# A change to a kernel

A Trainium2 kernel in raw Bass. Each change is traced through the code before it is run; then its result is given, and at the end why.

## The inputs

From the reference program:

~~~python
D_MODEL = 1024
BATCH = 1
SEQ = 1024
DEPTH = 2
D_A = D_MODEL
CONV_W = 3
D_B = D_MODEL
DH_B = 128
G_B = D_B // DH_B
CHUNK = 128
D_C = D_MODEL
DH_C = 64
H_C = D_C // DH_C
QBLK = 128
IN_AB = 4 * D_A + 3 * D_B
IN_C = 4 * D_C
N_EVEN = (DEPTH + 1) // 2
N_ODD = DEPTH // 2
EPS = 1e-6
kernel_name = "hybrid_conv_sgmlp_stickbreak_adaln"
_drawn_inputs = setup_inputs
def setup_inputs(seed: int = 0) -> dict:
    key = jax.random.key(seed)
    ks = jax.random.split(key, 16)
    def nrm(k, shape, scale):
        return jax.random.normal(k, shape, jnp.float32) * scale
    return {
        "x": nrm(ks[0], (BATCH, SEQ, D_MODEL), 1.0),
        "c": nrm(ks[1], (BATCH, D_MODEL), 1.0),
        "ln_g": 1.0 + nrm(ks[2], (DEPTH, D_MODEL), 0.1),
        "ada_w": nrm(ks[3], (DEPTH, D_MODEL, 3 * D_MODEL), D_MODEL ** -0.5),
        "ada_b": nrm(ks[4], (DEPTH, 3 * D_MODEL), 0.1),
        "w_in_ab": nrm(ks[5], (N_EVEN, D_MODEL, IN_AB), D_MODEL ** -0.5),
        "conv_w": nrm(ks[6], (N_EVEN, CONV_W, D_A), CONV_W ** -0.5),
        "sg_norm": 1.0 + nrm(ks[7], (N_EVEN, G_B, DH_B), 0.1),
        "sg_w": nrm(ks[8], (N_EVEN, G_B, CHUNK, CHUNK), CHUNK ** -0.5),
        "sg_b": 1.0 + nrm(ks[9], (N_EVEN, G_B, CHUNK), 0.1),
        "w_out_ab": nrm(ks[10], (N_EVEN, D_A + D_B, D_MODEL), (D_A + D_B) ** -0.5),
        "w_in_c": nrm(ks[11], (N_ODD, D_MODEL, IN_C), D_MODEL ** -0.5),
        "q_norm": 1.0 + nrm(ks[12], (N_ODD, DH_C), 0.1),
        "k_norm": 1.0 + nrm(ks[13], (N_ODD, DH_C), 0.1),
        "w_out_c": nrm(ks[14], (N_ODD, D_C, D_MODEL), D_C ** -0.5),
    }
def setup_inputs(seed=0):
    import zlib
    import numpy as np
    out = dict(_drawn_inputs(seed))
    spreads = {}
    factors = {'q_norm': 5.259, 'k_norm': 4.702}
    for name, (base, spread) in spreads.items():
        noise = np.random.default_rng([zlib.crc32(name.encode()), seed]).standard_normal(out[name].shape)
        drawn = base * np.exp(spread * noise) if base else spread * noise
        out[name] = __import__('jax').numpy.asarray(drawn.astype(out[name].dtype))
    for name, factor in factors.items():
        out[name] = (out[name] * factor).astype(out[name].dtype)
    return out
~~~

## The kernel

This version passes the check below. Parts that the changes do not touch are left out, as marked.

~~~python
from contextlib import ExitStack
import concourse.bass as bass
from concourse import mybir
F32 = mybir.dt.float32
F32R = mybir.dt.float32r
U32 = mybir.dt.uint32
ALU = mybir.AluOpType
ACT = mybir.ActivationFunctionType
AX_X = mybir.AxisListType.X
P = 128
SIGN = 0x80000000
MASKED = -2.0 ** 20
LN_EXP_SET = "natural_log_exp_and_others"
SILU_SET = "silu_and_others"
class Lin:
    def __init__(self, base, turn=0, coef=0):
        self.base, self.turn, self.coef = base, turn, coef
    def __add__(self, n):
        return Lin(self.base + n, self.turn, self.coef)
    def __sub__(self, n):
        return self + -n
    def __mul__(self, n):
        return Lin(self.base * n, self.turn, self.coef * n)
    def half(self):
        assert self.coef % 2 == 0
        return Lin(self.base // 2, self.turn, self.coef // 2)
    @property
    def v(self):
        return self.turn * self.coef + self.base if self.coef else self.base
    @property
    def positive(self):
        return self.base > 0
def hybrid_trunk(nc, x, c, ln_g, ada_w, ada_b, w_in_ab, conv_w, sg_norm, sg_w, sg_b,
                 w_out_ab, w_in_c, q_norm, k_norm, w_out_c, out):
    _, T, D = x.shape
    HT = T // 2
    NB = D // P
    NC = T // P
    CONV_W = conv_w.shape[1]
    G = sg_w.shape[1]
    DH = q_norm.shape[1]
    NP = D // (2 * DH)
    EPS = 1e-6
    NADA = 2 * 3 * NB
    NADA0 = 2 * NB
    assert T == 1024 and D == 1024 and DH == 64 and G == NB
    U_A = 0
    U_A2 = U_A + 4 * NB
    U_B = U_A2 + NB
    U_B2 = U_B + 3 * G
    U_C = U_B2 + NB
    U_D = U_C + 4 * NP
    U_LAST = U_D + NB
    N_A = NC
    N_A2 = N_A + 4 * NB
    N_B = N_A2 + NB
    N_B2 = N_B + 3 * G
    N_C = N_B2 + NB
    C_FILLS = 7
    N_D = N_C + C_FILLS * NP
    STEPS = 24
    chains = [(head, half) for head in range(2) for half in range(2)]
    steps = []
    for ci, (head, half) in enumerate(chains):
        last_block = 4 * half + 3
        for j in range(last_block, -1, -1):
            steps.append(dict(chain=ci, head=head, half=half, j=j, c0=max(0, P * j - HT * half),
                              diagonal=j >= 4 * half, first=j == last_block, last=j == 0))
    assert len(steps) == STEPS
    with ExitStack() as ctx:
        def sb(name, shape, dt=F32):
            return ctx.enter_context(nc.sbuf_tensor(name, shape, dt))
        def sem(name):
            return ctx.enter_context(nc.semaphore(name))
        def dram(name, shape):
            return nc.dram_tensor(name, shape, F32, kind="Internal").ap()
        xd0, xd1, xd2 = (dram(f"x_t{i}", [NB, P, T]) for i in range(3))
        yd = dram("y_t", [NP, P, T])
        with ExitStack() as start:
            xn, x_raw, start_R2, _, _, ada_acc, sq_sum = (
                start.enter_context(nc.sbuf_tensor(name, shape, F32)) for name, shape in (
# ... lines 82 to 91 left out
        QP = 6 * T
        Q, K, KL = ([[R2[:, par * QP + (3 * head + part) * T:par * QP + (3 * head + part + 1) * T]
                      for head in range(2)] for par in range(2)] for part in range(3))
        V = [R2[:, 12 * T + par * 2 * T:12 * T + (par + 1) * 2 * T].rearrange(
            "p (j h d) -> p j h d", j=NC, h=2) for par in range(2)]
# ... lines 97 to 104 left out
        FA = sb("FA", [P, 8 * T + 8])
# ... lines 106 to 114 left out
        WT = FA[:, 6 * T + 4:7 * T + 4].rearrange("p (g t) -> p g t", g=G)
# ... lines 116 to 138 left out
        C_C, C_LN, C_ADA = 0, NB, 3 * NB
        C_CONV = C_ADA + NADA
        C_SGN = C_CONV + CONV_W * NB
        C_QN = C_SGN + G
        C_KN = C_QN + 1
        NPRM = C_KN + 1
# ... lines 145 to 152 left out
        def bank(name):
            return ctx.enter_context(nc.psum_tensor(name, [P, HT], F32))
        PB = [bank("P0"), bank("P1")]
        ZB = [bank("Z0"), bank("Z1")]
        CB = [bank("C0"), bank("C1")]
        OB = [bank("O0"), bank("O1")]
        MB = OB[0]
# ... lines 160 to 171 left out
        consts, fr_ready = sem("consts"), sem("fr_ready")
        ce, xn_ready, xn_ready_p = sem("ce"), sem("xn_ready"), sem("xn_ready_p")
        sq_ready, sq_added, sum_done, rs_ready = (sem(n) for n in ("sq_ready", "sq_added", "sum_done", "rs_ready"))
        ht_ready, hh_ready = sem("ht_ready"), sem("hh_ready")
        hl_ready = [sem("hl_even"), sem("hl_odd")]
        x_saved = sem("x_saved")
        y_hi, y_lo = sem("y_hi"), sem("y_lo")
        xa_in = [sem(f"xa_in{s}") for s in range(2)]
        xa_out = [sem(f"xa_out{s}") for s in range(2)]
        sgw_in, sgw_masked, sgw_tr, wt_ready = sem("sgw_in"), sem("sgw_masked"), sem("sgw_tr"), sem("wt_ready")
        v_turned, ssq_ready, rv_ready, vn_ready = sem("v_turned"), sem("ssq_ready"), sem("rv_ready"), sem("vn_ready")
        sg_filled, sg_out = sem("sg_filled"), sem("sg_out")
        x1_in = [sem(f"x1_in{s}") for s in range(2)]
        y_prod, conv_step, gate_step, vn_step = sem("y_prod"), sem("conv_step"), sem("gate_step"), sem("vn_step")
        start_step, rms_ln, k_zeroed = sem("start_step"), sem("rms_ln"), sem("k_zeroed")
        gz_exp, e_exp, sp_free = (sem(n) for n in ("gz_exp", "e_exp", "sp_free"))
        o_sum, const_step, sgb_in = sem("o_sum"), sem("const_step"), sem("sgb_in")
        qk_sq, qk_rs, qk_n = sem("qk_sq"), sem("qk_rs"), sem("qk_n")
        q_hi, q_lo, k_hi, k_lo, v_hi = (sem(n) for n in ("q_hi", "q_lo", "k_hi", "k_lo", "v_hi"))
        gz_ln, gz_sig, gz_ready = sem("gz_ln"), sem("gz_sig"), sem("gz_ready")
        z_filled, z_copied, e_neg, e_ln = sem("z_filled"), sem("z_copied"), sem("e_neg"), sem("e_ln")
        sp_ready, sp_hi, sp_lo = sem("sp_ready"), sem("sp_hi"), sem("sp_lo")
        u_done, arg_ready, w_ready = sem("u_done"), sem("arg_ready"), sem("w_ready")
        p_hi, p_lo, pv_done = sem("p_hi"), sem("p_lo"), sem("pv_done")
        o_shifted, y_ready = sem("o_shifted"), sem("y_ready")
        y_saved = sem("y_saved")
        YS = NP - 2
        ys_in = [sem(f"ys_in{k}") for k in range(YS)]
        xo_in = [sem(f"xo_in{j}") for j in range(NB)]
        y7_hi, y7_lo = sem("y7_hi"), sem("y7_lo")
        d_filled, d_out = sem("d_filled"), sem("d_out")
        t_filled = sem("t_filled")
        t_out = [sem(f"t_out{s}") for s in range(2)]
        stored = sem("stored")
        HALF = [slice(0, HT), slice(HT, T)]
        ROWS = [slice(0, DH), slice(DH, P)]
        SUMS_AT, TURN_AT, SPLIT_AT = (8, 11, 14, 17), (20, 23), (4, 10, 16, 21)
        PRM_AT = 3
        XN_DVE = 5
        LOWERS = sum(not s["last"] for s in steps)
        def the_step(a):
            return steps[a % STEPS]
        def upto(b, a):
            return b * STEPS + (a + 1)
        def lowers_upto(b, a):
            return (b + a // STEPS) * LOWERS + sum(not s["last"] for s in steps[:a % STEPS + 1])
        def par_of(par, a):
            return 1 - par if 0 <= a < STEPS else par
        def slots(end):
            return range(STEPS + OUT_FROM) if end == STEPS else range(STEPS)
        OUT_FROM = 3
        out_parts = [(half, k, kind) for half in range(2) for k in range(NP - 1) for kind in range(3)]
        OUT_THIRD = len(out_parts) // 3
        OUT_SPLIT = {0: (0, 1), 1: (2, 3), 2: (4, 5), 3: (6,)}
        def cols(w, at, n=P):
            return w[:, bass.ds(at, n)].rearrange("(k p) n -> p k n", p=P)
        W_AB, W_C, W_OC = w_in_ab[0], w_in_c[0], w_out_c[0]
        W_OA, W_OB = w_out_ab[0, 0:D, :], w_out_ab[0, D:2 * D, :]
        A_B, A_C, A_X, A_Z, B_U, B_V, B_Z = (D * i for i in range(7))
        block = ctx.enter_context(nc.Block())
        @block.sync
        def _(sp):
            def load_unit(u, w, at):
                src = cols(w, at if isinstance(at, int) else sp.snap(at))
                slot = u.base % 2
                sp.wait_ge(w_hi, (u - 1).v)
                sp.wait_ge(w_lo, (u - 1).v)
                sp.dma_start(raw[:, slot], src).then_inc(raw_in[slot], 16)
            AHEAD = 3
            arrived = x_in + ada_in0
            for n in range(len(arrived)):
                if n >= AHEAD:
                    sp.wait_ge(arrived[n - AHEAD], 16)
                if n < NC // 2:
                    src = x[0, 2 * n * P:(2 * n + 2) * P, :].rearrange("(c t) n -> t c n", t=P)
                    sp.dma_start(x_raw[:, 2 * n:2 * n + 2, :], src).then_inc(x_in[n], 16)
                else:
                    k = n - NC // 2
                    sp.dma_start(ada_raw[:, k], ada_w[0, k * P:(k + 1) * P, 0:2 * D]).then_inc(ada_in0[k], 16)
            for m, w_at in enumerate((A_C, A_X)):
                sp.dma_start(raw[:, m], cols(W_AB, w_at)).then_inc(raw_in[m], 16)
            for a in range(2):
                for k, w_at in enumerate((A_C, A_X, A_Z, A_B)):
                    if a or k >= 2:
                        load_unit(Lin(U_A + 4 * a + k), W_AB, a * P + w_at)
            with sp.Fori(2, NB // 2 + 1) as i:
                for a in range(2):
                    for k, w_at in enumerate((A_C, A_X, A_Z, A_B)):
                        load_unit(Lin(U_A - 8 + 4 * a + k, i, 8), W_AB, i * (2 * P) + (w_at + (a - 2) * P))
            def load_pairs(u0, w):
                with sp.Fori(0, NB // 2) as i:
                    for a in range(2):
                        load_unit(Lin(u0 + a, i, 2), w, i * (2 * P) + a * P)
            load_pairs(U_A2, W_OA)
            with sp.Fori(0, G // 2) as i:
                for a in range(6):
                    w_at = (B_V, B_U, B_Z)[a % 3]
                    load_unit(Lin(U_B + a, i, 6), W_AB, i * (2 * P) + (w_at + (a // 3) * P))
            load_pairs(U_B2, W_OB)
            with sp.Fori(0, NP) as i:
                for a in range(4):
                    load_unit(Lin(U_C + a, i, 4), W_C, i * P + a * D)
            for j in range(4):
                load_unit(Lin(U_D + j), W_OC, j * P)
            for half in range(2):
                sp.wait_ge(filled[half], N_C + (NP - 1) * C_FILLS + 6)
            sp.wait_ge(y_saved, 16 * (NB + YS))
            for k in range(YS):
                sp.dma_start(y_in[:, k], yd[k]).then_inc(ys_in[k], 16)
            sp.wait_ge(pv_done, (NP - 1) * STEPS)
            for j in range(NB):
                sp.dma_start(xo[j], xd2[j]).then_inc(xo_in[j], 16)
            for j in range(4, NB):
                load_unit(Lin(U_D + j), W_OC, j * P)
            sp.wait_ge(w_hi, U_LAST - 1)
            sp.wait_ge(w_lo, U_LAST - 1)
            sp.dma_start(raw[:, 0], W_OC[(NP - 1) * P:NP * P, :].rearrange("p (j n) -> p j n", n=P)
                         ).then_inc(raw_in[0], 16)
            for ch in range(NC):
# ... lines 291 to 295 left out
        def _(pe):
            mm, turn = nc.tensor.matmul, nc.tensor.transpose
            def products(half, slot, H, L, ks, split_by=None, split_base=0):
                h, acc = HALF[half], PB[half][:]
                for k in ks:
                    if split_by is not None:
                        pe.wait_ge(split_by, split_base + k + 1)
                    mm(acc, wH[:, slot, k], H[:, k, h], start=k == 0, stop=False)
                    mm(acc, wH[:, slot, k], L[:, k, h], start=False, stop=False)
                    last = mm(acc, wL[:, slot, k], H[:, k, h], start=False, stop=k == NB - 1)
                return last
            def wait_split(u):
                pe.wait_ge(w_hi, (u + 1).v)
                pe.wait_ge(w_lo, (u + 1).v)
            def unit(u, n, H, L, split_by=None, split_base=0):
                wait_split(u)
                for half in range(2):
                    pe.wait_ge(emptied[half], n.v)
                    products(half, u.base % 2, H, L, range(NB), split_by, split_base).then_inc(filled[half], 1)
            def first_unit(u, n, H, L, hi_there, lo_there):
                wait_split(u)
                slot = u.base % 2
                for k in range(NB):
                    hi_there(k)
                    for half in range(2):
                        if k == 0:
                            pe.wait_ge(emptied[half], n.v)
                        h, acc = HALF[half], PB[half][:]
                        mm(acc, wH[:, slot, k], H[:, k, h], start=k == 0, stop=False)
                        mm(acc, wL[:, slot, k], H[:, k, h], start=False, stop=False)
                for k in range(NB):
                    lo_there(k)
                    for half in range(2):
                        last = mm(PB[half][:], wH[:, slot, k], L[:, k, HALF[half]], start=False, stop=k == NB - 1)
                        if k == NB - 1:
                            last.then_inc(filled[half], 1)
            def h_hi_there(layer):
                return lambda k: pe.wait_ge(hh_ready, NB * layer + k + 1)
            def h_lo_there(layer):
                return lambda k: pe.wait_ge(hl_ready[k % 2], NB // 2 * layer + k // 2 + 1)
            def y_hi_there(base):
                return lambda k: pe.wait_ge(y_hi, base + 2 * (k + 1))
            def y_lo_there(base):
                return lambda k: pe.wait_ge(y_lo, base + 2 * (k + 1))
            def ada_columns(done, src, dst):
                pe.wait_ge(*done)
                for m in range(src.shape[1] // P):
                    last = mm(dst(m), src[:, m * P:(m + 1) * P], ones[:, 0:1], start=True, stop=True)
                last.then_inc(ada_done, 1)
            def channel_sums(layer, k, first=False, last=False):
                for half in range(2):
                    pe.wait_ge(sq_ready, (k * 2 + (2 * NB * layer + half + 1)).v)
                    mm(CB[half][:], ones[:], sums_in[:, half], start=first, stop=last).then_inc(sum_done, 1)
            pe.wait_ge(consts, 1)
            for ch in range(NC):
# ... lines 351 to 365 left out
            def conv_units(i, streamed):
                for a in range(2):
                    for k in range(4):
                        u, n = Lin(U_A + 4 * a + k, i, 8), Lin(N_A + 4 * a + k, i, 8)
                        if streamed and not (a or k):
                            first_unit(u, n, hH, hL, h_hi_there(0), h_lo_there(0))
                        else:
                            unit(u, n, hH, hL)
                ada_columns((ada_used, Lin(NB, i, NB).v), ada_sum,
                            lambda m: MB[:, bass.ds(Lin(NADA0 + m, i, NB).v, 1)])
            conv_units(0, True)
            with pe.Fori(1, NB // 2) as i:
                conv_units(i, False)
            first_unit(Lin(U_A2), Lin(N_A2), yH, yL, y_hi_there(0), y_lo_there(0))
            unit(Lin(U_A2 + 1), Lin(N_A2 + 1), yH, yL)
            with pe.Fori(1, NB // 2) as i:
                for a in range(2):
                    unit(Lin(U_A2 + a, i, 2), Lin(N_A2 + a, i, 2), yH, yL)
# ... lines 384 to 388 left out
            pe.wait_ge(wt_ready, 2)
            with pe.Fori(0, G // 2) as i:
                for a in range(2):
                    u, n = Lin(U_B + 3 * a, i, 6), Lin(N_B + 3 * a, i, 6)
# ... lines 393 to 404 left out
                    for half in range(2):
                        for q in range(4):
                            ch = 4 * half + q
                            last = mm(CB[half][:, q * P:(q + 1) * P], vn[:, ch, :], WT[:, bass.ds(g.v, 1), :],
                                      start=True, stop=True)
                        last.then_inc(sg_filled, 1)
            first_unit(Lin(U_B2), Lin(N_B2), yH, yL, y_hi_there(2 * NB), y_lo_there(2 * NB))
            unit(Lin(U_B2 + 1), Lin(N_B2 + 1), yH, yL)
            with pe.Fori(1, NB // 2) as i:
                for a in range(2):
                    unit(Lin(U_B2 + a, i, 2), Lin(N_B2 + a, i, 2), yH, yL)
            for half in range(2):
                pe.wait_ge(sq_added, 2 * (NB - 3) + half + 1)
                mm(CB[half][:], ones[:], sq_sum[:, half], start=True, stop=False)
            channel_sums(1, Lin(NB - 1), last=True)
            def part(p, hu, third):
                kind, half = hu // 2, hu % 2
                if third == 0:
                    if half == 0:
                        wait_split(p * 4 + (U_C + kind))
                    pe.wait_ge(emptied[half], (p * C_FILLS + (N_C + (0, 1, 3, 5)[kind])).v)
                last = products(half, kind % 2, hH, hL, ((0, 1, 2), (3, 4, 5), (6, 7))[third])
                if third == 2:
                    last.then_inc(filled[half], 1)
            def norm_sum(p, which, half):
                pe.wait_ge(emptied[half], (p * C_FILLS + (N_C + (2, 4)[which])).v)
                pe.wait_ge(qk_sq, (p * 4 + (2 * which + half + 1)).v)
                mm(PB[half][:], pair_ones[:], sums_in[:, half], start=True, stop=True).then_inc(filled[half], 1)
            def turn_v(p, half):
                pe.wait_ge(emptied[half], (p * C_FILLS + (N_C + 6)).v)
                for q in range(4):
                    ch = 4 * half + q
                    last = turn(PB[half][:, q * P:(q + 1) * P], qr[:, ch * P:(ch + 1) * P], ident[:])
                last.then_inc(filled[half], 1)
            def scores(b, par, a):
# ... lines 440 to 443 left out
                if upto(b, a - 2).positive:
                    pe.wait_ge(z_copied, upto(b, a - 2).v)
                keys = slice(s["j"] * P, (s["j"] + 1) * P)
                qs = slice(s["half"] * HT + s["c0"], (s["half"] + 1) * HT)
                o = ZB[a % 2][:, s["c0"]:HT]
                q, k, kl = (x[par][s["head"]] for x in (Q, K, KL))
                mm(o, k[:, keys], q[:, qs], start=True, stop=False)
                if s["diagonal"]:
                    mm(ZB[a % 2][:, s["c0"]:s["c0"] + P], ident_r[:], mask_r[:], start=False, stop=False,
                       skip_group_check=True)
                mm(o, kl[:, keys], q[:, qs], start=False, stop=True).then_inc(z_filled, 1)
            def suffix(b, a, upper):
                s = the_step(a)
                if upper:
                    pe.wait_ge(sp_lo, upto(b, a).v)
                else:
                    pe.wait_ge(arg_ready, upto(b, a).v)
                o, w = CB[s["chain"] % 2][:, s["c0"]:HT], U_r if upper else Uc_r
                mm(o, w[:], spH[:, a % 2, s["c0"]:HT], start=upper and s["first"], stop=False, skip_group_check=True)
                mm(o, w[:], spL[:, a % 2, s["c0"]:HT], start=False, stop=upper and s["last"],
                   skip_group_check=True).then_inc(u_done if upper else sp_free, 1)
            def weighted_v(b, par, a):
                s, own = the_step(a), b + a // STEPS
                if a % STEPS == 0:
                    for half in range(2):
                        pe.wait_ge(emptied[half], (own * C_FILLS + (N_C + C_FILLS)).v)
                if s["first"] and (own * 4 + (s["chain"] - 1)).positive:
                    pe.wait_ge(o_sum, (own * 4 + (s["chain"] - 1)).v)
                pe.wait_ge(p_lo, upto(b, a).v)
                o, w = OB[s["chain"] % 2][:, s["c0"]:HT], V[par][:, s["j"], s["head"], :]
                mm(o, w, pH[:, s["c0"]:HT], start=s["first"], stop=False, skip_group_check=True)
                mm(o, w, pL[:, s["c0"]:HT], start=False, stop=s["last"],
                   skip_group_check=True).then_inc(pv_done, 1)
            parts = [(hu, third) for hu in range(8) for third in range(3)]
            def out_part(d):
                j, third = divmod(d, 3)
                slot = (U_D + j) % 2
                if third == 0:
                    wait_split(Lin(U_D + j))
                for half, k, kind in out_parts[third * OUT_THIRD:(third + 1) * OUT_THIRD]:
                    if k == 0 and kind == 0:
                        pe.wait_ge(emptied[half], N_D + j)
                    if j == 0 and half == 0:
                        pe.wait_ge(hh_ready, 2 * NB + k + 1)
                        pe.wait_ge(hl_ready[k % 2], NB + k // 2 + 1)
                    w, r = ((wH, hH), (wH, hL), (wL, hH))[kind]
                    last = mm(PB[half][:], w[:, slot, k], r[:, k, HALF[half]], start=k == 0 and kind == 0,
                              stop=k == NP - 2 and kind == 2)
                    if k == NP - 2 and kind == 2:
                        last.then_inc(filled[half], 1)
            def pair(p, par, first, end):
                b = p - 1
                if first == STEPS:
                    first_unit(Lin(U_C), Lin(N_C), hH, hL, h_hi_there(1), h_lo_there(1))
                for t in slots(end):
                    if first <= t - 2 < end:
                        weighted_v(b, par_of(par, t - 2), t - 2)
                    if first <= t < end:
                        suffix(b, t, True)
                    if first <= t + 3 < end:
                        scores(b, par_of(par, t + 3), t + 3)
                    if end == STEPS and t >= OUT_FROM:
                        out_part(t - OUT_FROM)
                    if end > STEPS:
                        for hu, third in parts[2 * t:2 * t + 2] if t < 2 else parts[t + 2:t + 3]:
                            if hu >= 2 or first < STEPS:
                                part(p, hu, third)
                        if t in SUMS_AT:
                            norm_sum(p, *divmod(SUMS_AT.index(t), 2))
                        if t in TURN_AT:
                            turn_v(p, TURN_AT.index(t))
                    if first <= t < end and not the_step(t)["last"]:
                        suffix(b, t, False)
            pe.wait_ge(k_zeroed, 1)
            pair(Lin(0), 0, STEPS, 2 * STEPS)
            pair(Lin(1), 1, 0, 2 * STEPS)
            with pe.Fori(0, NP // 2 - 1) as i:
                pair(Lin(2, i, 2), 0, -STEPS, 2 * STEPS)
                pair(Lin(3, i, 2), 1, -STEPS, 2 * STEPS)
            pair(Lin(NP), 0, -STEPS, STEPS)
            D_BANKS = PB + CB
            wait_split(Lin(U_LAST))
            def last_rows(half, j):
                n = half * NB + j
                if n < 2:
                    pe.wait_ge(emptied[n], N_D + NB)
                if n >= 4:
                    pe.wait_ge(d_out, n - 3)
                h, acc = HALF[half], D_BANKS[n % 4][:]
                mm(acc, wH[:, 0, j], hH[:, NP - 1, h], start=True, stop=False)
                mm(acc, wH[:, 0, j], hL[:, NP - 1, h], start=False, stop=False)
                mm(acc, wL[:, 0, j], hH[:, NP - 1, h], start=False, stop=True).then_inc(d_filled, 1)
            def turn_chunk(ch):
                for s in range(2):
                    if ch:
                        pe.wait_ge(t_out[s], ch)
                    for q in range(4):
                        j = 4 * s + q
                        pe.wait_ge(d_out, (ch // 4) * NB + j + 1)
                        last = turn(ZB[s][:, q * P:(q + 1) * P], xo[j][:, ch * P:(ch + 1) * P], ident[:])
                    last.then_inc(t_filled, 1)
            for half in range(2):
                pe.wait_ge(y7_lo, half + 1)
                for j in range(NB):
                    last_rows(half, j)
                    if half == 1 and j % 2:
                        turn_chunk(j // 2)
            for ch in range(NC // 2, NC):
                turn_chunk(ch)
        @block.scalar
        def _(act):
            f = nc.scalar.activation
            def copy(o, i):
                return nc.scalar.activation(o, i, ACT.Copy)
            def split_hi(u):
                slot = u.base % 2
                act.wait_ge(raw_in[slot], (u.half() * 16 + 16).v)
                copy(wH[:, slot], raw[:, slot]).then_inc(w_hi, 1)
            def unit_done(n):
                act.wait_ge(filled[1], (n + 1).v)
            nc.scalar.preload_act_table_set(LN_EXP_SET)
            for ch in range(NC):
                act.wait_ge(filled[1], ch + 1)
                copy(xT[:, 4:8, ch * P:(ch + 1) * P], PB[1][:].rearrange("p (k t) -> p k t", k=4)
                     ).then_inc(emptied[1], 1)
                if ch == PRM_AT + 1:
                    act.wait_ge(prm_ready, 1)
                    f(ca[:, 0, :], prm[:, C_C:C_C + NB], ACT.Exp, scale=-1.0).then_inc(ce, 1)
            def squares(layer, k):
                for half in range(2):
                    dst = sums_in[:, half]
                    if layer == 0 and k.base:
                        act.wait_ge(sum_done, 2 * k.base + half - 1)
                    elif layer and not (k.coef or k.base):
                        dst = sq_sum[:, half]
                    elif layer and (k.coef or k.base > 1):
                        act.wait_ge(sq_added, (k * 2 + (half - 3)).v)
                    src = xT[:, bass.ds(k.v, 1), HALF[half]] if k.coef else xT[:, k.base, HALF[half]]
                    f(dst, src, ACT.Square).then_inc(sq_ready, 1)
            def rms_of_x(layer):
                for half in range(2):
                    act.wait_ge(sum_done, 2 * NB + 2 * layer - 1 + half)
                    f(sums_in[:, half], CB[half][:], ACT.Ln, bias=eps_t[:], scale=1.0 / D).then_inc(rms_ln, 1)
                    act.wait_ge(rms_ln, 2 * layer + half + 1)
                    f(sums_in[:, half], sums_in[:, half], ACT.Exp, scale=-0.5).then_inc(rs_ready, 1)
            def h_hi(layer, of):
                for k in range(NB):
                    act.wait_ge(ht_ready, NB * layer + k + 1)
                    of(k).then_inc(hh_ready, 1)
# ... lines 593 to 603 left out
            for s in range(2):
                act.wait_ge(hl_ready[s], NB // 2)
            with act.Fori(0, NB) as i:
                u, n = Lin(U_A, i, 4), Lin(N_A, i, 4)
                for half in range(2):
# ... lines 609 to 619 left out
                for half in range(2):
                    act.wait_ge(emptied[half], (n + 4).v)
                    copy(yH[:, bass.ds(i, 1), HALF[half]], cv[:, HALF[half]]).then_inc(y_hi, 1)
            with act.Fori(0, NB // 2) as i:
                for a in range(2):
                    unit_done(Lin(N_A2 + a, i, 2))
                    split_hi(Lin(U_A2 + a + 2, i, 2))
            with act.Fori(0, G // 2) as i:
                for a in range(2):
                    u, n = Lin(U_B + 3 * a, i, 6), Lin(N_B + 3 * a, i, 6)
# ... lines 630 to 642 left out
            def finished_block(i, a):
                n = Lin(N_B2 + a, i, 2)
                unit_done(n)
                split_hi(Lin(U_B2 + a + 2, i, 2))
                for half in range(2):
                    act.wait_ge(emptied[half], (n + 1).v)
                squares(1, Lin(a, i, 2) if not isinstance(i, int) else Lin(a))
            finished_block(0, 0)
            finished_block(0, 1)
            with act.Fori(1, NB // 2) as i:
                for a in range(2):
                    finished_block(i, a)
# ... lines 655 to 657 left out
            def z_copy(b, a):
                s = the_step(a)
                act.wait_ge(z_filled, upto(b, a).v)
                if upto(b, a - 4).positive:
                    act.wait_ge(p_lo, upto(b, a - 4).v)
                copy(zs[a % 4][:, s["c0"]:HT], ZB[a % 2][:, s["c0"]:HT]).then_inc(z_copied, 1)
            def exp_abs(b, a):
                v = e[a % 3][:, the_step(a)["c0"]:HT]
                act.wait_ge(e_neg, upto(b, a).v)
                f(v, v, ACT.Exp).then_inc(e_exp, 1)
            def ln_abs(b, a):
                v = e[a % 3][:, the_step(a)["c0"]:HT]
                act.wait_ge(e_exp, upto(b, a).v)
                f(v, v, ACT.Ln, bias=1.0).then_inc(e_ln, 1)
            def weight(b, a):
                v = zs[a % 4][:, the_step(a)["c0"]:HT]
                act.wait_ge(arg_ready, upto(b, a).v)
                f(v, v, ACT.Exp).then_inc(w_ready, 1)
            def o_shift(b, a):
                s = the_step(a)
                act.wait_ge(pv_done, upto(b, a).v)
                mine, other = ROWS[s["head"]], ROWS[1 - s["head"]]
                copy(osh[mine, :], OB[s["chain"] % 2][other, :]).then_inc(o_shifted, 1)
            def pair(p, par, first, end):
                b = p - 1
                n = p * C_FILLS + N_C
                for t in slots(end):
                    if first <= t + 2 < end:
                        z_copy(b, t + 2)
                    if first <= t - 1 < end:
                        weight(b, t - 1)
                    if first <= t + 2 < end:
                        exp_abs(b, t + 2)
                        ln_abs(b, t + 2)
                    if first <= t - 2 < end and the_step(t - 2)["last"]:
                        o_shift(b, t - 2)
                    if end == STEPS:
                        for k in OUT_SPLIT.get(t, ()):
                            if k < YS:
                                act.wait_ge(ys_in[k], 16)
                                copy(hH[:, k], y_in[:, k]).then_inc(hh_ready, 1)
                            else:
                                act.wait_ge(y_ready, k * 4 + 4)
                                copy(hH[:, k], gz[k % 2]).then_inc(hh_ready, 1)
                        if t > OUT_FROM and (t - OUT_FROM) % 3 == 0:
                            j = (t - OUT_FROM) // 3 - 1
                            unit_done(Lin(N_D + j))
                            split_hi(Lin(U_D + j + 2))
# ... lines 706 to 755 left out
                    if t in SPLIT_AT:
                        kind = SPLIT_AT.index(t)
                        unit_done(n + (0, 1, 3, 5)[kind])
                        split_hi(p * 4 + (U_C + kind + 2))
            pair(Lin(0), 0, STEPS, 2 * STEPS)
            pair(Lin(1), 1, 0, 2 * STEPS)
            with act.Fori(0, NP // 2 - 1) as i:
                pair(Lin(2, i, 2), 0, -STEPS, 2 * STEPS)
                pair(Lin(3, i, 2), 1, -STEPS, 2 * STEPS)
            pair(Lin(NP), 0, -STEPS, STEPS)
            for half in range(2):
                act.wait_ge(y_ready, (NP - 1) * 4 + 3 + half)
                copy(hH[:, NP - 1, HALF[half]], gz[1][:, HALF[half]]).then_inc(y7_hi, 1)
            for ch in range(NC):
                for s in range(2 if ch < NC // 2 else 1):
                    act.wait_ge(t_filled, 2 * ch + s + 1)
                    copy(ot[ch][:, s * HT:(s + 1) * HT], ZB[s][:]).then_inc(t_out[s], 1)
        @block.vector
        def _(dve):
            tt, ts, stt, copy = (nc.vector.tensor_tensor, nc.vector.tensor_scalar,
                                 nc.vector.scalar_tensor_tensor, nc.vector.tensor_copy)
            def f32(ap):
                return ap.bitcast(F32)
            def split_lo(u):
                slot = u.base % 2
                dve.wait_ge(w_hi, (u + 1).v)
                tt(wL[:, slot], raw[:, slot], f32(wH[:, slot]), ALU.subtract).then_inc(w_lo, 1)
# ... lines 783 to 805 left out
            for k in range(NB):
                dve.wait_ge(ada_in0[k], 16)
                if k == 0:
                    dve.wait_ge(start_step, 6)
                    ts(ada_acc[:], ada_raw[:, k], ca[:, 0, k:k + 1], None, ALU.mult).then_inc(ada_used0, 1)
                else:
                    dve.wait_ge(ada_used0, k)
                    stt(ada_acc[:], ada_raw[:, k], ca[:, 0, k:k + 1], ada_acc[:], ALU.mult, ALU.add).then_inc(ada_used0, 1)
# ... lines 814 to 816 left out
            def modulation(lo, hi, done):
                dve.wait_ge(ada_done, done)
                tt(mod[:, lo:hi], MB[:, lo:hi], prm[:, C_ADA + lo:C_ADA + hi], ALU.add).then_inc(mod_ready, 1)
            def norm_gain(layer, ready):
                dve.wait_ge(mod_ready, ready)
                at = 3 * NB * layer + NB
                stt(gs[:, NB * layer:NB * layer + NB], mod[:, at:at + NB], 1.0,
                    prm[:, C_LN + NB * layer:C_LN + NB * layer + NB], ALU.add, ALU.mult).then_inc(start_step, 1)
# ... lines 825 to 827 left out
            for k in range(NB):
                dve.wait_ge(*((xn_ready, k + 1) if k < XN_DVE else (xn_ready_p, k - XN_DVE + 1)))
                ts(h_f[:, k], xn[:, k], gs[:, k:k + 1], mod[:, k:k + 1], ALU.mult, ALU.add).then_inc(ht_ready, 1)
                if k == 1:
# ... lines 832 to 841 left out
            def ada_block(i, k):
                dve.wait_ge(ada_in1[k % 2], (i * 64 + 16 * (k // 2 + 1)).v)
                c_k = ca[:, 0, k:k + 1]
                if k == 0:
                    dve.wait_ge(ada_done, (i + 1).v)
                    ts(ada_sum, ada_in[0], c_k, None, ALU.mult).then_inc(ada_used, 1)
                else:
                    dve.wait_ge(ada_used, (i * NB + k).v)
                    stt(ada_sum, ada_in[k % 2], c_k, ada_sum, ALU.mult, ALU.add).then_inc(ada_used, 1)
            def conv_block(i, a):
                u, n = Lin(U_A + 4 * a, i, 8), Lin(N_A + 4 * a, i, 8)
                j = Lin(a, i, 2)
                def conv_done(k):
                    dve.wait_ge(conv_step, (j * 4 + k).v)
                def tap(w):
                    return prm[:, bass.ds((j + (C_CONV + w * NB)).v, 1)]
# ... lines 858 to 884 left out
                for half in range(2):
                    dve.wait_ge(y_hi, (j * 2 + (half + 1)).v)
                    tt(yL[:, bass.ds(j.v, 1), HALF[half]], cv[:, HALF[half]], f32(yH[:, bass.ds(j.v, 1), HALF[half]]),
                       ALU.subtract).then_inc(y_lo, 1)
            with dve.Fori(0, NB // 2) as i:
                for a in range(2):
                    conv_block(i, a)
            modulation(NADA0, NADA, 5)
            norm_gain(1, 2)
            def residual(j, n, dst, gate, loaded):
                for half in range(2):
                    dve.wait_ge(filled[half], (n + 1).v)
                    if half == 0:
                        loaded()
                    d = dst(HALF[half])
                    stt(d, PB[half][:], gate, d, ALU.mult, ALU.add).then_inc(emptied[half], 1)
            def mod_col(base, i, coef):
                return mod[:, bass.ds(Lin(base, i, coef).v, 1)]
            dve.wait_ge(mod_ready, 2)
            with dve.Fori(0, NB // 2) as i:
                for a in range(2):
                    residual(None, Lin(N_A2 + a, i, 2), lambda h, a=a: xa[a][:, h], mod_col(2 * NB + a, i, 2),
# ... lines 907 to 913 left out
            for a in range(2):
                dve.wait_ge(xa_out[a], 16 * (NB // 2))
            with dve.Fori(0, G // 2) as i:
                for a in range(2):
                    u, n = Lin(U_B + 3 * a, i, 6), Lin(N_B + 3 * a, i, 6)
# ... lines 919 to 952 left out
                    for half in range(2):
                        dve.wait_ge(y_hi, (g * 2 + (2 * NB + half + 1)).v)
                        tt(yL[:, bass.ds(g.v, 1), HALF[half]], cv[:, HALF[half]],
                           f32(yH[:, bass.ds(g.v, 1), HALF[half]]), ALU.subtract).then_inc(y_lo, 1)
            with dve.Fori(0, NB // 2) as i:
                for a in range(2):
                    residual(None, Lin(N_B2 + a, i, 2),
# ... lines 960 to 975 left out
            def negated(b, a):
                s = the_step(a)
                dve.wait_ge(z_copied, upto(b, a).v)
                if upto(b, a - 3).positive:
                    dve.wait_ge(sp_lo, upto(b, a - 3).v)
                ts(e[a % 3][:, s["c0"]:HT].bitcast(U32), zs[a % 4][:, s["c0"]:HT].bitcast(U32), SIGN, None,
                   ALU.bitwise_or).then_inc(e_neg, 1)
            def softplus(b, a):
                s = the_step(a)
                v = e[a % 3][:, s["c0"]:HT]
                dve.wait_ge(e_ln, upto(b, a).v)
                stt(v, zs[a % 4][:, s["c0"]:HT], 0.0, v, ALU.max, ALU.add).then_inc(sp_ready, 1)
                dve.wait_ge(sp_ready, upto(b, a).v)
                if upto(b, a - 2).positive:
                    if the_step(a - 2)["last"]:
                        dve.wait_ge(u_done, upto(b, a - 2).v)
                    else:
                        dve.wait_ge(sp_free, lowers_upto(b, a - 2).v)
                copy(spH[:, a % 2, s["c0"]:HT], v).then_inc(sp_hi, 1)
            def exponent(b, a):
                s = the_step(a)
                v = zs[a % 4][:, s["c0"]:HT]
                dve.wait_ge(u_done, upto(b, a).v)
                tt(v, v, CB[s["chain"] % 2][:, s["c0"]:HT], ALU.subtract).then_inc(arg_ready, 1)
            def weight_hi(b, a):
                v = slice(the_step(a)["c0"], HT)
                dve.wait_ge(w_ready, upto(b, a).v)
                if upto(b, a - 1).positive:
                    dve.wait_ge(pv_done, upto(b, a - 1).v)
                copy(pH[:, v], zs[a % 4][:, v]).then_inc(p_hi, 1)
            def gated(b, par, a):
                s, own = the_step(a), b + a // STEPS
                mine, sums = ROWS[s["head"]], own * 4 + (s["chain"] + 1)
                dve.wait_ge(o_shifted, sums.v)
                tt(osh[mine, :], OB[s["chain"] % 2][mine, :], osh[mine, :], ALU.add).then_inc(o_sum, 1)
                dve.wait_ge(o_sum, sums.v)
                dve.wait_ge(gz_ready, (own * 2 + 2).v)
                d = gz[par][mine, HALF[s["half"]]]
                tt(d, d, osh[mine, :], ALU.mult).then_inc(y_ready, 1)
            def out_sum(n):
                j, half = divmod(n, 2)
                dve.wait_ge(filled[half], N_D + j + 1)
                if half == 0:
                    dve.wait_ge(xo_in[j], 16)
                d = xo[j][:, HALF[half]]
                stt(d, PB[half][:], mod[:, 5 * NB + j:5 * NB + j + 1], d, ALU.mult, ALU.add).then_inc(emptied[half], 1)
            def pair(p, par, first, end):
                b = p - 1
                n = p * C_FILLS + N_C
                for t in slots(end):
                    if end == STEPS and t > OUT_FROM:
                        j, third = divmod(t - OUT_FROM, 3)
                        if third == 0:
                            out_sum(2 * j - 1)
                        if third == 2:
                            out_sum(2 * j)
                    if first <= t + 2 < end:
                        negated(b, t + 2)
                    if first <= t - 1 < end:
                        weight_hi(b, t - 1)
                    if first <= t + 1 < end:
                        softplus(b, t + 1)
                    if first <= t < end:
                        exponent(b, t)
                    if first <= t - 3 < end and the_step(t - 3)["last"]:
                        gated(b, par_of(par, t - 3), t - 3)
                    if end == STEPS:
                        for k in OUT_SPLIT.get(t - 1, ()):
                            dve.wait_ge(hh_ready, 2 * NB + k + 1)
                            tt(hL[:, k], y_in[:, k] if k < YS else gz[k % 2], f32(hH[:, k]), ALU.subtract
                               ).then_inc(hl_ready[k % 2], 1)
                        continue
                    if t in (10, 13, 16, 19):
# ... lines 1049 to 1055 left out
                        if which == 0:
                            for head in range(2):
                                own = ROWS[head]
                                copy(Q[par][head][own, h], r[own, h]).then_inc(q_hi, 1)
                        else:
                            for head in range(2):
                                own, other = ROWS[head], ROWS[1 - head]
# ... lines 1063 to 1086 left out
                    if t in (21, 23):
# ... lines 1088 to 1092 left out
                        tt(V[par][:, blocks, 1, 0:DH], src[:, :, 1, :], f32(V[par][:, blocks, 1, DH:P]), ALU.subtract
                           ).then_inc(emptied[half], 1)
            pair(Lin(0), 0, STEPS, 2 * STEPS)
            pair(Lin(1), 1, 0, 2 * STEPS)
            with dve.Fori(0, NP // 2 - 1) as i:
                pair(Lin(2, i, 2), 0, -STEPS, 2 * STEPS)
                pair(Lin(3, i, 2), 1, -STEPS, 2 * STEPS)
            pair(Lin(NP), 0, -STEPS, STEPS)
            for half in range(2):
                dve.wait_ge(y7_hi, half + 1)
                h = HALF[half]
                tt(hL[:, NP - 1, h], gz[1][:, h], f32(hH[:, NP - 1, h]), ALU.subtract).then_inc(y7_lo, 1)
            out_sum(2 * NB - 1)
            D_BANKS = PB + CB
# ... lines 1107 to 1118 left out
        def _(pool):
            g = nc.gpsimd
            def rows(at, src):
                pool.dma_start(prm_rows[at:at + src.shape[0], 0:src.shape[1]], src).then_inc(prm_in, 16)
# ... lines 1123 to 1131 left out
            def own(instruction):
                instruction.then_inc(const_step, 1)
                steps_of[0] += 1
            def own_wait():
                pool.wait_ge(const_step, steps_of[0])
# ... lines 1137 to 1163 left out
            def xa_load(j, at):
                s = j.base % 2
                pool.dma_start(xa[s][:], at).then_inc(xa_in[s], 16)
            xa_load(Lin(0), xd0[0])
            xa_load(Lin(1), xd0[1])
            def ada_block(i, k, w, at):
                if i.coef or k >= 2:
                    pool.wait_ge(ada_used, (i * NB + (k - 1)).v)
                pool.dma_start(ada_in[k % 2], w[k * P:(k + 1) * P, at]).then_inc(ada_in1[k % 2], 16)
            for k in range(NB):
                ada_block(Lin(0), k, ada_w[0], slice(2 * D, 3 * D))
            with pool.Fori(2, NB // 2 + 1) as i:
                for k in range(NB):
                    ada_block(Lin(-1, i, 1), k, ada_w[1], bass.ds(i * D - 2 * D, D))
# ... lines 1178 to 1184 left out
            def xa_store(n, at, s, turns):
                pool.wait_ge(emptied[0], (n + 1).v)
                pool.wait_ge(emptied[1], (n + 1).v)
                pool.dma_start(at, xa[s][:]).then_inc(xa_out[s], 16)
            with pool.Fori(0, NB // 2 - 1) as i:
                for a in range(2):
                    xa_store(Lin(N_A2 + a, i, 2), xd1[bass.ds(Lin(a, i, 2).v, 1)], a, i)
                    pool.wait_ge(xa_out[a], Lin(16, i, 16).v)
                    pool.dma_start(xa[a][:], xd0[bass.ds(Lin(a + 2, i, 2).v, 1)]).then_inc(xa_in[a], 16)
            for a in range(2):
                xa_store(Lin(N_A2 + NB - 2 + a), xd1[NB - 2 + a], a, 0)
            with pool.Fori(0, G) as i:
                pool.wait_ge(ssq_ready, Lin(1, i, 1).v)
                g.tensor_tensor(rv[:], ssq[:], minus_half[:], ALU.pow).then_inc(rv_ready, 1)
# ... lines 1199 to 1201 left out
            def x1_load(j, at):
                pool.dma_start(xT[:, bass.ds(j.v, 1)] if j.coef else xT[:, j.base], at).then_inc(x1_in[j.base % 2], 16)
            def x2_store(i, a):
                for half in range(2):
                    pool.wait_ge(emptied[half], Lin(N_B2 + a + 1, i, 2).v)
                j = Lin(a, i, 2)
                pool.dma_start(xd2[bass.ds(j.v, 1)].rearrange("o p t -> p o t"), xT[:, bass.ds(j.v, 1)]
                               ).then_inc(y_saved, 16)
            x1_load(Lin(0), xd1[0])
            x1_load(Lin(1), xd1[1])
            def add_squares(j):
                for half in range(2):
                    pool.wait_ge(sq_ready, (j * 2 + (2 * NB + half + 1)).v)
                    g.tensor_tensor(sq_sum[:, half], sq_sum[:, half], sums_in[:, half], ALU.add).then_inc(sq_added, 1)
            with pool.Fori(0, NB // 2 - 1) as i:
                for a in range(2):
                    x2_store(i, a)
# ... lines 1219 to 1223 left out
            def minus(o, i, hi):
                return g.tensor_tensor(o, i, hi.bitcast(F32), ALU.subtract)
            def softplus_lo(b, a):
                v = slice(the_step(a)["c0"], HT)
                pool.wait_ge(sp_hi, upto(b, a).v)
                minus(spL[:, a % 2, v], e[a % 3][:, v], spH[:, a % 2, v]).then_inc(sp_lo, 1)
            def weight_lo(b, a):
                v = slice(the_step(a)["c0"], HT)
                pool.wait_ge(p_hi, upto(b, a).v)
                minus(pL[:, v], zs[a % 4][:, v], pH[:, v]).then_inc(p_lo, 1)
            def pair(p, par, first, end):
                b = p - 1
                for t in slots(end):
                    if first <= t - 1 < end:
                        weight_lo(b, t - 1)
                    if first <= t + 1 < end:
                        softplus_lo(b, t + 1)
                    if end == STEPS and t > OUT_FROM and (t - OUT_FROM) % 3 == 0:
                        u = Lin(U_D + (t - OUT_FROM) // 3 + 1)
                        pool.wait_ge(w_hi, (u + 1).v)
                        minus(wL[:, u.base % 2], raw[:, u.base % 2], wH[:, u.base % 2]).then_inc(w_lo, 1)
                    if first <= t - 3 < end and t == 2 and end > STEPS:
                        own = b + (t - 3) // STEPS
                        pool.wait_ge(y_ready, (own * 4 + 4).v)
                        pool.dma_start(yd[bass.ds(own.v, 1)] if own.coef else yd[own.base],
                                       gz[par_of(par, t - 3)][:]).then_inc(y_saved, 16)
                    if end == STEPS:
                        continue
                    if t - 1 in SPLIT_AT:
                        kind = SPLIT_AT.index(t - 1)
                        u = p * 4 + (U_C + kind + 2)
                        pool.wait_ge(w_hi, (u + 1).v)
                        ks = slice(0, NB // 2)
                        minus(wL[:, kind % 2, ks], raw[:, kind % 2, ks], wH[:, kind % 2, ks])
                    if t - 2 in SPLIT_AT:
                        kind = SPLIT_AT.index(t - 2)
                        ks = slice(NB // 2, NB)
                        minus(wL[:, kind % 2, ks], raw[:, kind % 2, ks], wH[:, kind % 2, ks]).then_inc(w_lo, 1)
            pair(Lin(0), 0, STEPS, 2 * STEPS)
            pair(Lin(1), 1, 0, 2 * STEPS)
            with pool.Fori(0, NP // 2 - 1) as i:
                pair(Lin(2, i, 2), 0, -STEPS, 2 * STEPS)
                pair(Lin(3, i, 2), 1, -STEPS, 2 * STEPS)
            pair(Lin(NP), 0, -STEPS, STEPS)
            pool.wait_ge(y_saved, 16 * (NB + YS))
_INS = ["x", "c", "ln_g", "ada_w", "ada_b", "w_in_ab", "conv_w", "sg_norm", "sg_w", "sg_b", "w_out_ab", "w_in_c",
        "q_norm", "k_norm", "w_out_c"]
def kernel(**inputs):
    import numpy as _np
    import concourse.bacc as _bacc
    from concourse.bass_utils import run_bass_kernel_spmd as _run
    nc = _bacc.Bacc("TRN2", target_bir_lowering=False, num_devices=1)
    arrays, args = {}, []
    for name in _INS:
        a = _np.ascontiguousarray(inputs[name])
        arrays[f"in_{name}"] = a
        args.append(nc.dram_tensor(f"in_{name}", a.shape, mybir.dt.from_np(a.dtype), kind="ExternalInput").ap())
    shape = tuple(inputs["x"].shape)
    args.append(nc.dram_tensor("out_x", shape, F32, kind="ExternalOutput").ap())
# ... lines 1283 to 1286 left out
~~~

## The check

Each version is built for the chip and then run in the instruction-level simulator with its race detector on. The run must end, and the outputs must be finite and agree with the reference within bounds. A version can fail by a data race, a semaphore race, a deadlock, NaN or inf, wrong values, a read of memory that it has not written, or a refusal by the build. The simulator fills memory that was never written with NaN and refuses most reads of bytes that still belong to an earlier tile.

## Change 1, to the kernel above

~~~diff
--- before.py
+++ after.py
@@ -222,7 +222,7 @@
         OUT_FROM = 3
         out_parts = [(half, k, kind) for half in range(2) for k in range(NP - 1) for kind in range(3)]
         OUT_THIRD = len(out_parts) // 3
-        OUT_SPLIT = {0: (0, 1), 1: (2, 3), 2: (4, 5), 3: (6,)}
+        OUT_SPLIT = {1: (0, 1), 2: (2, 3), 3: (4, 5, 6)}
         def cols(w, at, n=P):
             return w[:, bass.ds(at, n)].rearrange("(k p) n -> p k n", p=P)
         W_AB, W_C, W_OC = w_in_ab[0], w_in_c[0], w_out_c[0]
~~~

### Trace

1. The diff has one hunk. `OUT_SPLIT` changes from `{0: (0, 1), 1: (2, 3), 2: (4, 5), 3: (6,)}` to `{1: (0, 1), 2: (2, 3), 3: (4, 5, 6)}`. It sets the slots of the last `pair` in which ACT writes `hH[:, k]` (`hh_ready`) and, one slot later, DVE writes `hL[:, k]` (`hl_ready[k % 2]`). No shape, bank or buffer changes.

2. Coverage: k = 0..6 still appears once each, in ascending order. The totals of `hh_ready` and `hl_ready` are unchanged, and both readers use `.get(..., ())`, so missing key 0 raises nothing. This closes.

3. New slots in `pair(Lin(NP), 0, -STEPS, STEPS)`, where b = 7 and t runs 0..26:
 - ACT: k 0,1 at t=1; k 2,3 at t=2; k 4,5,6 at t=3.
 - DVE reads `OUT_SPLIT.get(t - 1, ())`: k 0,1 at t=2; k 2,3 at t=3; k 4,5,6 at t=4. Formerly k 4,5 fell at t=3.

4. What does PE need at its first `out_part`? `out_parts` has 2·7·3 = 42 entries, so `OUT_THIRD` is 14. At t=3 PE runs `out_part(0)` over entries 0..13, all half 0: k 0..3 with three kinds each, then k=4 with kinds 0 and 1. For each, `if j == 0 and half == 0` waits `hh_ready, 2 * NB + k + 1` and `hl_ready[k % 2], NB + k // 2 + 1`. For k=4 that is `hh_ready` >= 21 and `hl_ready[0]` >= 11.

5. Who brings `hl_ready[0]` to 11? The waits `NB // 2 * layer + k // 2 + 1` give the two layers 4 each, so 8 stand before this pair. DVE adds k=0 at t=2 (9), k=2 at t=3 (10), k=4 at t=4 (11). Lines 832 to 841, left out, hold the layer-0 part; the base of 8 rests on the printed waits. So `out_part(0)` at PE slot 3 requires DVE to reach the end of its slot 4.

6. Can ACT supply the `hh_ready` half? At t=3, `z_copy` of a=5 needs scores(5), issued by PE at t=2. `weight` of a=2 needs `exponent(2)`, which DVE runs at t=2 after PE's upper suffix(2) at t=2. `hH` for k=4 follows on `ys_in[4]`, which SP loads after the saved stores. ACT gives 21 without needing PE beyond slot 3. That half closes.

7. Can DVE finish slot 4 while PE stands in slot 3? In order, DVE meets:
 - `out_sum`: t=4 gives third = 1, so none runs.
 - `negated(b, 6)`: needs `z_copied` for 6. PE issued scores(6) at t=3 before `out_part(0)`, and ACT copies it at t=4. This passes.
 - `weight_hi(b, 3)`: `w_ready` for 3 needs `arg_ready` for 3, from DVE slot 3, whose `u_done` comes from PE's suffix(3, upper), issued before `out_part(0)`. This passes.
 - Then `dve.wait_ge(pv_done, upto(b, a - 1).v)` with a=3: upto(7, 2) = 7·24 + 3 = 171.

8. Who raises `pv_done` to 171? PE's `weighted_v(b, ..., t - 2)` with a=2 runs at t=4. PE slot 3 runs weighted_v(1), giving 170, then suffix, scores, `out_part(0)`. Slot 4 lies behind the blocked wait in the PE instruction stream. The Trainium skill's PSUM page has matmuls start and complete in program order; its TensorE page lets only weight loads be pulled ahead, so weighted_v(2) cannot overtake.

9. The cycle: PE slot 3 waits for `hl_ready[0]` >= 11. That increment is on DVE in slot 4, behind `weight_hi(3)`. That waits for `pv_done` >= 171, which is on PE in slot 4, behind `out_part(0)`. No other printed line raises `pv_done`. `OUT_SPLIT` precedes nothing in DVE's slot; it comes after `gated`, so the position offers no escape.

10. Was the same cycle present with the old map? There k=4 was in DVE slot 3, after `weight_hi(2)`, which needs `pv_done` 170 from weighted_v(1), issued in PE slot 3 before `out_part(0)`. That closed. Old k=6 was in DVE slot 4, and PE first asks for it in `out_part(1)` at slot 4, after weighted_v(2). The old map had exactly no slack for k=4, and the change moves it one slot too late.

11. Remaining places: `gz[0]` for k=6 is read by ACT at t=3 as before, after `y_ready` 28. `hH` and `hL` writers keep their readers' semaphores, so the shift adds no race. The left-out ACT lines 706 to 755 likely do not supply `pv_done`, which PE's `weighted_v` raises.

12. Weighing: no race, space or value fault is found before the stall. The cycle depends on program order and fixed counts only, so it holds on every schedule. The forecast is that the run stops in the last pair with PE waiting on `hl_ready[0]` and DVE on `pv_done`.

Verdict before the run: it deadlocks (chance of passing: 2 in 100).

### Result

The version deadlocked.

~~~text
DeadlockException: Deadlock detected!
simulate(): machine quiescent with 21 timeline(s) still parked — deadlock:
  core 0 I-10581: parked on SemWait { wait: SyncWait { sync_type: semaphore, id: 195, ant_name: Some("p_hi"), wait_mode: sem_ge_imm, wait_value: Some(172), wait_reg: None }, receive_overhead_ns: 35 }
  core 0 I-373: parked on SemWait { wait: SyncWait { sync_type: semaphore, id: 102, ant_name: Some("w_hi"), wait_mode: sem_ge_imm, wait_value: Some(107), wait_reg: None }, receive_overhead_ns: 0 }
  core 0 I-4533: parked on SemWait { wait: SyncWait { sync_type: semaphore, id: 140, ant_name: Some("hl_even"), wait_mode: sem_ge_imm, wait_value: Some(11), wait_reg: None }, receive_overhead_ns: 29 }
[cut]
~~~

## Trying a fix

Step 9 found this cycle. `hl_even` 11 is PE's k=4 wait; `p_hi` 172 is Pool's `weight_lo(3)`, starved by DVE's blocked `weight_hi(3)`; `w_hi` 107 is SP downstream. The message is cut. Only k=4 must move to key 2; the later start stays.

~~~diff
--- before.py
+++ after.py
@@ -223,5 +223,5 @@
         out_parts = [(half, k, kind) for half in range(2) for k in range(NP - 1) for kind in range(3)]
         OUT_THIRD = len(out_parts) // 3
-        OUT_SPLIT = {1: (0, 1), 2: (2, 3), 3: (4, 5, 6)}
+        OUT_SPLIT = {1: (0, 1), 2: (2, 3, 4), 3: (5, 6)}
         def cols(w, at, n=P):
             return w[:, bass.ds(at, n)].rearrange("(k p) n -> p k n", p=P)
~~~

DVE now raises `hl_ready[0]` to 11 in slot 3, where `weight_hi(2)` needs only `pv_done` 170, issued before `out_part(0)`. PE first asks for k=5 and k=6 in `out_part(1)` at slot 4, after `weighted_v(2)` and `suffix(4)`, so DVE slot 4 can finish. Order and totals stay. The remaining risk is a left-out alias of `y_in` exposed by the later k=5 read; the printed `xo` loads are not ordered behind the old read either, so it weighs little. Chance of passing: 95 in 100.

The patched version passed the check.

The pass confirms that the cycle is gone and that the check found no second fault behind it; the patched version was not run on a chip. It cures the fault. Only k=4 returns to its former slot; the other moved entries stay late. "Only k=4 must move to key 2" is too strict: moving DVE's `hL` loop ahead of `weight_hi` would also break the cycle on the printed lines, untested.

## Why change 1 failed

An engine's stream stops at an unmet wait, so a wait closes only if its increment does not lie behind that wait, even by way of another engine. The Trainium skill's TensorE page lets only weight loads be pulled ahead of matmuls, so a chip would hang too (not run). Before the change, `2: (4, 5)` protected k=4: DVE produced it behind only those `weighted_v` calls that PE issues ahead of `out_part(0)`.

The trace in hindsight. The forecast was right and by the real cause. Steps 7 to 9 decided it and hold, and so does the recount in step 4. Step 5's base of 8 leaned on printed waits because lines were left out; the deadlock and the later pass agree with it. Step 9 left unmentioned `softplus` for a=5 in DVE slot 4, which adds no second edge: a=3 is the last step of its chain, so `softplus` waits for `u_done` of a=3, which comes from PE's upper suffix issued before `out_part(0)`. The trace also missed `exponent` for a=4 in that slot, which does add a second edge: it waits for `u_done` 173, raised by PE's upper suffix in slot 4 behind `out_part(0)`, so lifting the `pv_done` wait alone would not have freed the run. Step 10's lack of slack marked the repair: in the patched version k=4 is back in DVE slot 3, and k=5 can wait for slot 4 because PE first asks for it in `out_part(1)`, after `weighted_v(2)`.

To carry over. When a producer's slot moves in a multi-engine slot schedule, find the first consumer entry that needs each item, then check every wait ahead of the producer in its new slot against what the consumer's engine has issued before it blocks.
